# A change to a kernel

A Trainium2 kernel in raw Bass. Each change is traced through the code before it is run; then its result is given, and at the end why.

## The inputs

From the reference program:

~~~python
D_MODEL = 1024
BATCH = 1
SEQ = 512
DEPTH = 2
GRID_W = 64
CTX_LEN = 256
EPS = 1e-6
RET_HEADS = 8
RET_DV = D_MODEL // RET_HEADS
RET_DK = RET_DV // 2
RET_CHUNK = 128
ROPE_BASE = 10000.0
CONF_WIDTH = D_MODEL // 2
CONF_TAPS = 31
HY_WIDTH = D_MODEL // 2
HY_ORDER = 2
HY_SHORT_TAPS = 3
HY_BANDS = 16
HY_EMB = 2 * HY_BANDS + 1
HY_HIDDEN = 64
HY_DECAY_SHORT_PCT = 0.3
HY_DECAY_LONG_PCT = 1.5
HY_DECAY_TARGET = 1e-2
PEER_HEADS = 8
PEER_NKEYS = 128
PEER_EXPERTS = PEER_NKEYS * PEER_NKEYS
PEER_DKEY = D_MODEL // PEER_HEADS
PEER_TOPK = 16
PEER_TOKEN_BLOCK = 128
N_BRANCH = 3
OFF_Q = 0
OFF_K = OFF_Q + RET_HEADS * RET_DK
OFF_V = OFF_K + RET_HEADS * RET_DK
OFF_G = OFF_V + RET_HEADS * RET_DV
OFF_CONF = OFF_G + RET_HEADS * RET_DV
OFF_HY = OFF_CONF + 2 * CONF_WIDTH
OFF_GATE = OFF_HY + (HY_ORDER + 1) * HY_WIDTH
IN_COLS = OFF_GATE + N_BRANCH * D_MODEL
kernel_name = "hybrid_retention_conformer_hyena_peer_dit"
~~~

The reference program's inputs, by name, type and shape:

~~~text
x: float32 [1, 512, 1024]
c: float32 [1, 1024]
ctx: float32 [1, 256, 1024]
c_ctx: float32 [1024]
ada_w: float32 [2, 1024, 6144]
ada_b: float32 [2, 6144]
norm1_g: float32 [2, 1024]
norm2_g: float32 [2, 1024]
w_in: float32 [2, 1024, 8704]
ret_decay_logit: float32 [2, 2, 8]
ret_gn_g: float32 [2, 1024]
w_br_ret: float32 [2, 1024, 1024]
conf_dw_w: float32 [2, 31, 512]
conf_dw_b: float32 [2, 512]
conf_ln_g: float32 [2, 512]
conf_ln_b: float32 [2, 512]
w_br_conf: float32 [2, 512, 1024]
hy_short_w: float32 [2, 3, 1536]
hy_short_b: float32 [2, 1536]
hy_w1: float32 [2, 33, 64]
hy_b1: float32 [2, 64]
hy_freq: float32 [2, 64]
hy_w2: float32 [2, 64, 64]
hy_b2: float32 [2, 64]
hy_w3: float32 [2, 64, 2048]
hy_b3: float32 [2, 2048]
hy_bias: float32 [2, 2, 512]
w_br_hy: float32 [2, 512, 1024]
w_out: float32 [2, 1024, 1024]
peer_wq: float32 [2, 1024, 1024]
peer_keys: float32 [2, 8, 2, 128, 64]
peer_u: float32 [2, 16384, 1024]
peer_v: float32 [2, 16384, 1024]
final_g: float32 [1024]
~~~

## The kernel

This version passes the check below. Parts that the changes do not touch are left out, as marked.

~~~python
import math
from contextlib import ExitStack
import numpy as np
import concourse.bass as bass
from concourse import mybir
F32 = mybir.dt.float32
U32 = mybir.dt.uint32
F32R = mybir.dt.float32r
BF16 = mybir.dt.bfloat16
ALU = mybir.AluOpType
ACT = mybir.ActivationFunctionType
AX = mybir.AxisListType
ds = bass.ds
P = 128
D = 1024
KC = D // P
SEQ, CTX = 512, 256
DEPTH = 2
# ... lines 19 to 38 left out
        self.sem = stack.enter_context(nc.semaphore(name))
        self.base = 0
    def at(self, n):
        return n + self.base
    def add(self, n):
        self.base += n
def build(nc, xT, cT, ctxT, final_g, ada, mix, peer_u, peer_uv, peer_rows, peer_v, par, hw1, hw2, hw3, keys, k_mats, k_rope,
          k_dec, k_decc, k_feat_x, k_feat_c, k_win_x, k_win_c, k_dft_x, k_dft_c, out):
    stack = ExitStack()
    with stack:
        M0 = -(-(14208 + NPAR + 265) // 8) * 8
# ... lines 50 to 55 left out
        ctx_rows_d = nc.dram_tensor("ctx_rows_scratch", (2, P, D), F32, kind="Internal").ap()
        ctx_ids_d = nc.dram_tensor("ctx_ids_scratch", (2, P, P), U32, kind="Internal").ap()
# ... lines 58 to 62 left out
        bank_free = new("bank_free")
# ... lines 64 to 89 left out
        ctx_in, ctx_free, ctx_gelu = new("ctx_slots_loaded"), new("ctx_rows_free"), new("ctx_gelu_ready")
# ... lines 91 to 97 left out
        def area(at, *shape):
            n = int(np.prod(shape))
            v = flat(at, n)
            if len(shape) == 2:
                v = v.rearrange("p (a b) -> p a b", b=shape[1])
            if len(shape) == 3:
                v = v.rearrange("p (a b c) -> p a b c", b=shape[1], c=shape[2])
            return v
# ... lines 106 to 142 left out
        def v_block(l, i):
            return peer_uv[l * NK * P + i * P:l * NK * P + (i + 1) * P, D:2 * D]
# ... lines 145 to 149 left out
        def load_ahead(eng, n):
            at, j = place[0] + 4, 0
            ahead = order[at:at + n]
            while j < len(ahead):
                kind, l, first = ahead[j]
                whole = 4
                while ahead[j + whole - 1:j + whole + 1][1:] == [(kind, l, first + whole)]:
                    whole += 4
                if kind != "peer" and whole > 4:
                    with eng.Fori(0, whole // 4) as i:
                        for k in range(4):
                            eng.wait_ge(blocks_done.sem, blocks_done.at(4 * i + (j + k + 1)))
                            eng.dma_start(ring[:, k, :], tables[kind][l, ds(4 * i + (first + k), 1)].rearrange("o p n -> p (o n)"))\
# ... lines 163 to 168 left out
        def streamed(n, products):
            place[0] += n
            blocks_done.add(n)
            bank_free.add(products)
            for k in range(4):
                loaded[k].add(16 * n // 4)
        def pe_linear(pe, first, n, act, T):
            with pe.Fori(0, n // 4) as i:
                for k in range(4):
                    pe.wait_ge(loaded[k].sem, loaded[k].at(16 * i + (4 * first + 16)))
                    pe.wait_ge(bank_free.sem, bank_free.at(4 * i + (first + k + 1)))
# ... lines 180 to 186 left out
        def pe_products(pe, out, lhs, rhs, first, last):
            for j, (x, y) in enumerate(((0, 0), (0, 1), (1, 0))):
                done = pe.matmul(out, lhs[x], rhs[y], start=first and j == 0, stop=last and j == 2)
# ... lines 190 to 228 left out
        def pe_split_block(pe, hi2, first, n0, j, k, x, T):
            pe.wait_ge(block_lo.sem, block_lo.at(j + (n0 + k + 1)))
            pe.wait_ge(bank_free.sem, bank_free.at(j + (first + k + 1)))
            for kc in range(KC):
                c = slice(kc * P, (kc + 1) * P)
                last = pe_products(pe, ps[:, k, 0:T], (hi2[:, k % 2, c], ring_lo[:, k, c]),
                                   (x[0][:, kc, :], x[1][:, kc, :]), kc == 0, kc == KC - 1)
            last.then_inc(blocks_done.sem, 1)
        def pe_split_linear(pe, hi2, first, n0, n, x, T):
            with pe.Fori(0, n // 4) as i:
                for k in range(4):
                    pe_split_block(pe, hi2, first, n0, 4 * i, k, x, T)
        def pe_linear_after_norm(pe, hi2, n, x, T):
            for j in range(2, n):
                pe_split_block(pe, hi2, 0, 0, 4 * (j // 4), j % 4, x, T)
        ctx_weight = area(M0 + 38312, P)
        ctx_id = area(M0 + 38160, P).bitcast(U32)
        ctx_gate = area(M0 + 38032, P)
        ctx_h = area(M0 + 37008, D)
        ctx_out = area(8192, D)
        def gather_ctx(pool, table, bufs, first, end, freed=0):
            for q in range(end - first):
                if q >= len(bufs):
                    pool.wait_ge(ctx_free.sem, ctx_free.at(freed + q - len(bufs) + 1))
                pool.indirect_dma_start(bufs[q % len(bufs)], None, table,
                                        bass.IndirectOffsetOnAxis(ap=ctx_id[:, first + q:first + q + 1], axis=0))\
# ... lines 255 to 267 stand in the diff
                dve.drain()
                dve.scalar_tensor_tensor(ctx_out, x, ctx_weight[:, q:q + 1], ctx_out, ALU.mult, ALU.add).then_inc(ctx_free.sem, 1)
        def shares(total, parts, first=0):
            at = [first + total * n // parts for n in range(parts + 1)]
            return list(zip(at, at[1:]))
        def counted_ctx(bufs, n):
            for k in range(len(bufs)):
                ctx_rows_in[k].add(16 * len(range(k, n, len(bufs))))
            ctx_free.add(n)
        filter_in = [new("filter_weights_loaded"), new("filter_window_loaded"), new("filter_dft_loaded")]
        def load_filter_weights(sp, l):
            at = M0 + 33920
            sp.dma_start(area(at, HID)[0:EMB, :], hw1[l]).then_inc(filter_in[0].sem, 16)
            sp.dma_start(area(at + 64, HID)[0:HID, :], hw2[l]).then_inc(filter_in[0].sem, 16)
            sp.dma_start(area(at + 128, 2048)[0:HID + 1, :], hw3[l]).then_inc(filter_in[0].sem, 16)
        def load_filter_features(sp, s):
            T = T_OF[s]
            k_feat = k_feat_x if s == "X" else k_feat_c
            sp.dma_start(area(M0 + 36096 + (512 if s == "C" else 0), T)[0:EMB, :], k_feat).then_inc(filter_in[0].sem, 16)
        def load_filter_tables(sp, s):
            nt = T_OF[s] // P
            k_win, k_dft = (k_win_x, k_dft_x) if s == "X" else (k_win_c, k_dft_c)
            sp.dma_start(area(M0 + 4224, nt * 1024), k_win).then_inc(filter_in[1].sem, 16)
            sp.dma_start(area(M0 + 16512, nt * T_OF[s]), k_dft[0]).then_inc(filter_in[2].sem, 16)
        with nc.Block() as block:
# ... lines 293 to 307 left out
            def _(act):
                act.wait_ge(consts_in.sem, consts_in.at(80))
                act.activation(cs_sig, cs, ACT.Sigmoid).then_inc(act_a.sem, 1)
            @block.vector
            def _(dve):
                dve.memset(eps, EPS)
                dve.memset(lt[:, 0, :], 0.0).then_inc(bank_free.sem, 4)
                dve.wait_ge(act_a.sem, act_a.at(1))
                dve.tensor_tensor(cs, cs, cs_sig, ALU.mult)
# ... lines 317 to 355 left out
                def _(sp):
                    load_ahead(sp, 48)
                @block.tensor
                def _(pe):
                    with pe.Fori(0, 4) as i:
                        pe_ada(pe, 3 * i)
                @block.scalar
                def _(act):
                    with act.Fori(0, 4) as i:
                        act_ada(act, 3 * i)
                @block.vector
                def _(dve):
                    dve_ada(dve)
# ... lines 369 to 372 left out
                def _(sp):
                    sp.dma_start(pars, par[l]).then_inc(consts_in.sem, 16)
                @block.scalar
                def _(act):
                    act.wait_ge(dve_a.sem, dve_a.at(1))
                    act.activation(lt[:, 1, :], lt[:, 0, :], ACT.Exp).then_inc(act_a.sem, 1)
# ... lines 379 to 444 left out
                def _(sp):
                    if l == 0 and s == "X":
                        load_filter_tables(sp, s)
                    sp.wait_ge(spectrum_made.sem, spectrum_made.at(2 * nt))
                    for o in range(2):
                        sp.dma_start(spec_d[SEG[s], o, :, 0:nt * 1024], flat(a + 3072 + nt * 1024 * o, nt * 1024))\
                          .then_inc(store_done.sem, 16)
                    sp.wait_ge(store_done.sem, store_done.at(32))
# ... lines 453 to 589 left out
                def _(pe):
                    for kc in range(KC):
                        pe.wait_ge(act_a.sem, act_a.at(kc + 1))
                        last = pe.matmul(ps[:, 7, 0:T], mean_d, dst[:, kc, :], start=kc == 0, stop=kc == KC - 1)
                    last.then_inc(pe_a.sem, 1)
                @block.vector
                def _(dve):
                    dve.wait_ge(root_ready.sem, root_ready.at(1))
                    dve.reciprocal(rs, rs)
                    dve.drain()
                    for kc in range(KC):
                        dve.tensor_tensor(dst[:, kc, :], res[s][:, kc, :], rs, ALU.mult).then_inc(dve_a.sem, 1)
# ... lines 602 to 667 left out
            m = {"T": T, "nt": T // P}
            b = M0
            m["u"] = area(b, 8, T)
            m["qk"] = area(b + 4096, 8 * T)
            m["merged"] = area(b + 4096, 8, T)
            m["v"] = area(b + 8192, m["nt"], 1024)
            m["fwd"] = area(b + 8192, m["nt"], 2, T // 2)
            m["k_dft"] = k_dft_x if s == "X" else k_dft_c
            m["g"] = area(b + 12288, 8 * T)
            m["cp"] = area(b + 16384, 4, T + 2 * HALF)
            m["hc"] = area(b + 18552, 4, T)
            m["hp"] = area(b + 20600, 12, T + 2)
            m["hp_flat"] = flat(b + 20600, 6168)
            m["rest"] = r = b + 26768
            m["ret"] = b + 18552
            m["project_split"] = (split_tensor("pu_hi" + s, r, KC, T), split_tensor("pu_lo" + s, r + 4096, KC, T),
                                  split_tensor("p_ring_hi" + s, r + 8192, 2, 1024))
            m["merge_split"] = (split_tensor("mu_hi" + s, b + 8192, KC, T), split_tensor("mu_lo" + s, b + 12288, KC, T),
                                split_tensor("m_ring_hi" + s, b + 16384, 2, 1024))
            m["branch_split"] = (split_tensor("hc_hi" + s, r + 2048, 4, T), split_tensor("hc_lo" + s, b + 20600, 4, T),
                                 split_tensor("z_hi" + s, r + 4096, 4, T), split_tensor("z_lo" + s, b + 22648, 4, T))
            return m
        both = {s: places(s) for s in ("C", "X")}
        r = both["X"]["rest"]
# ... lines 692 to 697 stand in the diff
            total = 44 if full else 12
            off = 0 if full else 4
            tmp = area(m["ret"], 4, T)
            qk, v, g = m["qk"], m["v"], m["g"]
            u_hi, u_lo, hi2 = m["project_split"]
            head_sum = lt[:, 3:5, 0:nt]
            bufs = [area(M0 + 20600 + 1024 * k, D) for k in range(6)]
            late = [area(m["ret"] + 1024 * k, D) for k in range(2)]
# ... lines 706 to 714 stand in the diff
                    if beside:
                        sp.dma_start(ctx_id, ctx_ids_d[1]).then_inc(ctx_in.sem, 16)
                        if beside == "adds":
                            sp.dma_start(ctx_gate, ctx_gates_d[1]).then_inc(ctx_in.sem, 16)
                        else:
                            sp.dma_start(ctx_h, ctx_rows_d[1]).then_inc(ctx_in.sem, 16)
                    load_ahead(sp, total)
                if beside:
                    @block.gpsimd
# ... lines 724 to 731 stand in the diff
                    with pe.Fori(0, 2) as i:
                        for k in range(4):
                            pe.wait_ge(loaded[k].sem, loaded[k].at(16 * i + (4 * n_qk + 16)))
                            pe.wait_ge(bank_free.sem, bank_free.at(4 * i + (n_qk + k + 1)))
                            for tt in range(nt):
                                for kc in range(KC):
                                    last = pe.matmul(ps[:, k, tt * P:(tt + 1) * P], m["u"][:, kc, tt * P:(tt + 1) * P],
                                                     ring[:, k, kc * P:(kc + 1) * P], start=kc == 0, stop=kc == KC - 1)
                            last.then_inc(blocks_done.sem, 1)
                    if full:
                        pe_split_linear(pe, hi2, 16, 8, 28, (u_hi, u_lo), T)
                @block.scalar
                def _(act):
                    def rounder(first, n0):
                        return lambda j, k: act_round_block(act, hi2, j + first, n0, k)
                    def sigmoid(first):
                        def finish(i, k):
                            act.wait_ge(blocks_done.sem, blocks_done.at(4 * i + (first + k + 1)))
                            act.wait_ge(bank_free.sem, bank_free.at(4 * i + (first + k + 1)))
                            act.activation(tmp[:, k, :], ps[:, k, 0:T], ACT.Sigmoid).then_inc(gate_ready.sem, 1)
                        return finish
                    def nothing(i, k):
                        pass
                    if beside == "adds":
                        act.activation(ctx_weight, ctx_weight, ACT.Gelu_apprx_tanh).then_inc(ctx_gelu.sem, 1)
# ... lines 757 to 763 left out
                def _(dve):
                    def rest(n0):
                        return lambda j, k: dve_rest_block(dve, hi2, j + n0, k)
                    def keep_qk(i, k):
                        dve.wait_ge(blocks_done.sem, blocks_done.at(4 * i + (k + 1)))
                        dve.tensor_copy(qk[:, ds(4 * T * i + (off + k) * T, T)], ps[:, k, 0:T]).then_inc(bank_free.sem, 1)
                    def keep_v(i, k):
# ... lines 771 to 774 left out
                        dve.scalar_tensor_tensor(v[:, :, ds(4 * P * i + k * P, P)], head_sum[:, k % 2].unsqueeze(2).broadcast_to([P, nt, P]),
                                                 -1.0 / DV, x, ALU.mult, ALU.add).then_inc(bank_free.sem, 1)
                    def keep_g(i, k):
                        dve.wait_ge(gate_ready.sem, gate_ready.at(4 * i + (k + 1)))
                        dve.tensor_tensor(g[:, ds(4 * T * i + k * T, T)], ps[:, k, 0:T], tmp[:, k, :], ALU.mult)\
                           .then_inc(bank_free.sem, 1)
                    cp_flat = m["cp"].rearrange("p a b -> p (a b)")
                    cstep = T + 2 * HALF
                    def keep_glu(i, k):
                        if k % 2:
                            dve.wait_ge(gate_ready.sem, gate_ready.at(2 * i + (8 + (k + 1) // 2)))
                            dve.tensor_tensor(cp_flat[:, ds(2 * cstep * i + (k // 2) * cstep + HALF, T)],
                                              ps[:, k - 1, 0:T], tmp[:, k, :], ALU.mult).then_inc(bank_free.sem, 2)
                    hp_flat = m["hp"].rearrange("p a b -> p (a b)")
                    hstep = T + 2
                    def with_ctx(keep, first):
                        def finish(i, k):
                            keep(i, k)
                            at, end = parts_of[first + 4 * i + k]
                            work = ctx_adds if beside == "adds" else ctx_dots
                            if first < 32:
                                work(dve, bufs, 0, at, end)
                            else:
                                work(dve, late, EARLY, at, end, bufs)
                        return finish if beside else keep
                    def keep_hp(i, k):
                        dve.wait_ge(blocks_done.sem, blocks_done.at(4 * i + (32 + k + 1)))
                        dve.tensor_copy(hp_flat[:, ds(4 * hstep * i + k * hstep + 1, T)], ps[:, k, 0:T]).then_inc(bank_free.sem, 1)
                    if beside:
                        dve.wait_ge(ctx_in.sem, ctx_in.at(32))
                    if beside == "adds":
                        dve.memset(ctx_out, 0.0)
                        dve.wait_ge(ctx_gelu.sem, ctx_gelu.at(1))
                        dve.tensor_tensor(ctx_weight, ctx_weight, ctx_gate, ALU.mult)
                        dve.drain()
                    skewed_after_norm(n_qk, rest(0), with_ctx(keep_qk, 0))
                    if beside:
# ... lines 812 to 817 left out
                    if full:
                        dve.memset(m["cp"][:, :, 0:HALF], 0.0)
                        dve.memset(m["cp"][:, :, HALF + T:], 0.0)
                        skewed(dve, 8, rest(8), with_ctx(keep_g, 16), False, True, beside)
                        skewed(dve, 8, rest(16), with_ctx(keep_glu, 24), True, True, beside)
# ... lines 823 to 825 left out
                        skewed(dve, 12, rest(24), with_ctx(keep_hp, 32), True, False, beside)
# ... lines 827 to 832 left out
            if beside:
                ctx_in.add(32)
                counted_ctx(bufs, EARLY)
                counted_ctx(late, LATE)
            if beside == "adds":
# ... lines 838 to 847 left out
                def _(sp):
                    sp.dma_start(cos, k_rope[0]).then_inc(consts_in.sem, 16)
                    sp.dma_start(sin, k_rope[1]).then_inc(consts_in.sem, 16)
                @block.tensor
                def _(pe):
                    for n in range(8):
                        if n >= 2:
                            pe.wait_ge(dve_a.sem, dve_a.at(n - 1))
                        pe.matmul(ps[:, n % 2, :], rotate, qk[:, n * 512:(n + 1) * 512], start=True, stop=True)\
                          .then_inc(pe_a.sem, 1)
                @block.vector
                def _(dve):
                    dve.wait_ge(consts_in.sem, consts_in.at(32))
                    for n in range(8):
                        x = qk[:, n * 512:(n + 1) * 512]
                        dve.wait_ge(pe_a.sem, pe_a.at(n + 1))
                        dve.tensor_tensor(t[:, n % 2, :], ps[:, n % 2, :], sin, ALU.mult).then_inc(dve_a.sem, 1)
                        dve.tensor_tensor(x, x, cos, ALU.mult)
                        dve.drain()
                        dve.tensor_tensor(x, x, t[:, n % 2, :], ALU.add)
# ... lines 868 to 870 left out
        def stage_retention(s, m):
# ... lines 872 to 902 left out
            with nc.Block() as block:
                @block.sync
                def _(sp):
                    sp.dma_start(lag, k_dec).then_inc(consts_in.sem, 16)
                    sp.dma_start(decc.rearrange("p a b -> p (a b)"), k_decc).then_inc(consts_in.sem, 16)
# ... lines 908 to 1016 left out
                def _(dve):
                    def make_exponents(c, h):
                        head = 2 * c + h
                        dve.wait_ge(back_ready.sem, back_ready.at(head + 1))
                        table = tables[c % 2][h]
                        dve.scalar_tensor_tensor(table, lag, lg[:, head:head + 1], table, ALU.mult, ALU.min).then_inc(exponents.sem, 1)
# ... lines 1023 to 1099 left out
        def stage_conformer(s, m):
# ... lines 1101 to 1113 left out
            with nc.Block() as block:
                @block.sync
                def _(sp):
                    sp.dma_start(m["fwd"].rearrange("p a b c -> p (a b c)"), m["k_dft"][0]).then_inc(consts_in.sem, 16)
                    load_ahead(sp, 16)
                @block.tensor
                def _(pe):
                    def merge_block(i, k):
                        pe.wait_ge(loaded[k].sem, loaded[k].at(16 * i + 16))
                        pe.wait_ge(bank_free.sem, bank_free.at(4 * i + (k + 1)))
# ... lines 1124 to 1144 left out
                def _(act):
                    def gate(i, k):
                        act.wait_ge(blocks_done.sem, blocks_done.at(4 * i + (k + 1)))
                        act.wait_ge(bank_free.sem, bank_free.at(4 * i + (k + 1)))
# ... lines 1149 to 1165 left out
                def _(dve):
                    def merge(i, k):
                        dve.wait_ge(blocks_done.sem, blocks_done.at(4 * i + (k + 1)))
                        dve.wait_ge(gate_ready.sem, gate_ready.at(2 * i + (k + 1) // 2))
                        dve.tensor_tensor(mg[:, ds(2 * T * i + (k // 2) * T, T)], ps[:, k, 0:T], tmp[:, k - 1, :], ALU.mult)\
                           .then_inc(bank_free.sem, 2)
                    def taps(first, n):
                        for tap in range(n):
                            dve.drain()
                            for c in range(CT4):
                                dve.scalar_tensor_tensor(hc[:, c, :], cp_flat[:, ds(first + (tap + c * step), T)],
                                                         w[:, ds(first + (tap + c * TAPS), 1)], hc[:, c, :], ALU.mult, ALU.add)
# ... lines 1178 to 1215 left out
        def stage_hyena(s, m):
# ... lines 1217 to 1257 left out
                def _(sp):
                    sp.dma_start(m["hp_flat"][:, 0:nt * 1024], spec_d[SEG[s], 0, :, 0:nt * 1024]).then_inc(gates_in[0].sem, 16)
                    sp.dma_start(inv.rearrange("p a b c -> p (a b c)"), k_dft[1]).then_inc(consts_in.sem, 16)
                    sp.dma_start(spec[1][0], spec_d[SEG[s], 1, :, 0:2048]).then_inc(gates_in[1].sem, 16)
                    if ne > 1:
                        sp.wait_ge(spectrum_read.sem, spectrum_read.at(1))
                        sp.dma_start(spec[1][1], spec_d[SEG[s], 1, :, 2048:4096]).then_inc(gates_in[0].sem, 16)
# ... lines 1265 to 1353 left out
                            at = 2 * (u % 2) + c
                            dve.wait_ge(pe_c.sem, pe_c.at(2 * u + c + 1))
                            zc = z[:, at, :]
                            pairs = zc.rearrange("p (m q) -> p m q", q=2)
                            dve.scalar_tensor_tensor(pairs, pairs, bias[:, 4 * o + at:4 * o + at + 1],
                                                     ps[:, 2 + c, 0:T].rearrange("p (q m) -> p m q", q=2), ALU.mult, ALU.add)
                            dve.drain()
                            dve.tensor_tensor(zc, zc, hs[:, 4 * o + 4 + at, :], ALU.mult).then_inc(hyena_out.sem, 1)
                    for u in range(4):
                        combine(u, 0)
                        if u > 0:
                            finish(u - 1)
                        if ne > 1:
                            combine(u, 1)
                    finish(3)
            consts_in.add(16)
            gates_in[0].add(16 * ne)
            gates_in[1].add(16)
            pe_a.add(4)
            pe_b.add(4 * ne)
            pe_c.add(8)
            act_a.add(4)
            odd_out.add(4 * ne)
            spectrum_read.add(ne - 1)
# ... lines 1378 to 1395 stand in the diff
                        k, c, kind = n % 4, n // 3, n % 3
                        pe.wait_ge(block_lo.sem, block_lo.at(12 * i + (n + 1)))
                        w = (hi2[:, k % 2, :], ring_lo[:, k, :])
                        def product(bank, x, first):
                            for j in range(len(x[0])):
                                at = slice((first + j) * P, (first + j + 1) * P)
                                last = pe_products(pe, ps[:, bank, 0:T], [v[:, at] for v in w], [v[j] for v in x],
                                                   j == 0, j == len(x[0]) - 1)
                            return last
                        def chunks(hi, lo):
                            return [[v[:, j, :] for j in range(v.shape[1])] for v in (hi, lo)]
                        if kind < 2:
                            pe.wait_ge(bank_free.sem, bank_free.at(12 * i + (3 * c + 1)))
                            last = product(2 * (c % 2) + kind, chunks(u_hi, u_lo), 0)
                        else:
                            if c == 0 and n == 2:
                                pe.wait_ge(dve_a.sem, dve_a.at(3))
                            product(4 + 2 * (c % 2), chunks(hc_hi, hc_lo), 0)
                            last = product(5 + 2 * (c % 2), chunks(z_hi, z_lo), 4)
                        last.then_inc(blocks_done.sem, 1)
                    pe.wait_ge(dve_a.sem, dve_a.at(1))
                    with pe.Fori(0, 2) as i:
                        for n in range(12):
                            merge_block(i, n)
# ... lines 1420 to 1423 left out
                            c, kind = n // 3, n % 3
                            act.wait_ge(blocks_done.sem, blocks_done.at(12 * i + (n + 1)))
                            act.activation(tmp[:, 2 * (c % 2) + kind, :], ps[:, 2 * (c % 2) + kind, 0:T], ACT.Sigmoid)\
                               .then_inc(gate_ready.sem, 1)
                    act_round(act, m["u"], u_hi)
                    act_round_block(act, hi2, 0, 0, 0)
                    act_round(act, m["hc"], hc_hi)
                    act_round(act, z, z_hi)
                    for i in range(2):
                        for n in range(12):
                            if 12 * i + n < 23:
                                act_round_block(act, hi2, 12 * i, 0, n + 1)
                            gate(i, n)
                @block.vector
                def _(dve):
                    def merge(i, c):
                        dve.wait_ge(gate_ready.sem, gate_ready.at(8 * i + (2 * c + 2)))
                        dve.wait_ge(blocks_done.sem, blocks_done.at(12 * i + (3 * c + 3)))
                        for r in range(2):
                            dve.tensor_tensor(part[:, 2 * (c % 2) + r, :], ps[:, 4 + 2 * (c % 2) + r, 0:T], tmp[:, 2 * (c % 2) + r, :], ALU.mult)
                        dve.drain()
                        dve.tensor_tensor(part[:, 2 * (c % 2), :], part[:, 2 * (c % 2), :], part[:, 2 * (c % 2) + 1, :], ALU.add)
                        dve.drain()
                        x = mg[:, ds(4 * T * i + c * T, T)]
# ... lines 1448 to 1453 stand in the diff
                        for n in range(12):
                            if 12 * i + n < 23:
# ... lines 1456 to 1461 stand in the diff
            block_hi.add(24)
            block_lo.add(24)
            streamed(24, 24)
        def stage_linear(s, x, split, evacuate, after_norm=False):
            T = T_OF[s]
            x_hi, x_lo, hi2 = split
            with nc.Block() as block:
                @block.sync
                def _(sp):
                    load_ahead(sp, 8)
                @block.tensor
                def _(pe):
                    if after_norm:
                        pe_linear_after_norm(pe, hi2, 8, (x_hi, x_lo), T)
                    else:
                        pe.wait_ge(dve_a.sem, dve_a.at(1))
                        pe_split_linear(pe, hi2, 0, 0, 8, (x_hi, x_lo), T)
                @block.scalar
                def _(act):
                    if after_norm:
                        skewed_after_norm(8, lambda j, k: act_round_block(act, hi2, j, 0, k), lambda i, k: None)
                        return
                    act_round(act, x, x_hi)
                    skewed(act, 8, lambda j, k: act_round_block(act, hi2, j, 0, k), lambda i, k: None, False, False)
                @block.vector
                def _(dve):
                    def keep(i, k):
                        dve.wait_ge(blocks_done.sem, blocks_done.at(4 * i + (k + 1)))
                        evacuate(dve, i, k).then_inc(bank_free.sem, 1)
                    if after_norm:
                        skewed_after_norm(8, lambda j, k: dve_rest_block(dve, hi2, j, k), keep)
                        return
                    dve_rest(dve, x, x_hi, x_lo, 0)
                    skewed(dve, 8, lambda j, k: dve_rest_block(dve, hi2, j, k), keep, False, False)
# ... lines 1496 to 1498 left out
            block_hi.add(8)
            block_lo.add(8)
            streamed(8, 8)
        mod_flat = mod.rearrange("p a b -> p (a b)")
        def stage_out(s, m):
            T = T_OF[s]
            def add(dve, i, k):
                x = res_flat[s][:, ds(4 * T * i + k * T, T)]
                gate = mod_flat[:, ds(8 * i + (2 * (16 + k) + SEG[s]), 1)]
                return dve.scalar_tensor_tensor(x, ps[:, k, 0:T], gate, x, ALU.mult, ALU.add)
            stage_linear(s, m["merged"], m["merge_split"], add)
        def mixer(l, s):
            m = both[s]
            beside = None if s == "C" else "dots" if l < DEPTH - 1 else "adds"
            stage_norm_split(s, 0, m["u"], area(M0 + 8192, T_OF[s]), area(M0 + 8704, KC, T_OF[s]), m["project_split"])
            stage_project(s, m, True, beside)
            if beside == "adds":
                stage_merge_ctx()
                stage_norm_split("C", 0, late_ctx["u"], area(late_ctx["rest"], CTX), area(M0 + 18552, KC, CTX),
                                 late_ctx["project_split"])
                stage_project("C", late_ctx, False)
            if s == "X":
                stage_rope(m)
# ... lines 1522 to 1528 stand in the diff
        gate_half = [area(M0 + 12288 + 8192 * h, NK, 64) for h in range(2)]
        qp = area(M0 + 28672, 8 * SEQ)
        keys_sb = area(M0 + 32768, 8, 256)
        small = M0 + 34816
        DENSE = 3
        TD = DENSE * P
        GATHERED = {0: [("X", 3), ("C", 0)], 1: [("X", 3)]}
        row_id = [area(7808 + 128 * g, P).bitcast(U32) for g in range(2)]
        gate_in = area(M0 + 38144, P)
        ctx_ids = [area(M0 + 128 * t, P).bitcast(U32) for t in range(2)]
        ctx_gates = [area(M0 + 256 + 128 * t, P) for t in range(2)]
        ctx_turned = area(M0 + 1024, 2, D)
        def slot_gate(l):
            g = len(GATHERED[l])
            return area(M0 + 37888, P, g)
        def stage_select(l, s, with_ada):
            T = T_OF[s]
            dense = DENSE if s == "X" else 0
            gathered = [3] if s == "X" else [0, 1]
            nt = dense + len(gathered)
            CHUNKS = 32
            top = area(small + 1024, 8, 2, TOPK)
            top_i = area(small + 1280, 8, 2, TOPK)
# ... lines 1552 to 1576 left out
            with nc.Block() as block:
                @block.sync
                def _(sp):
# ... lines 1580 to 1584 left out
                    def load(n, first, end):
                        for k in range(first, end):
# ... lines 1587 to 1695 left out
                def _(dve):
                    def hots(t, first, end):
                        if t < 0 or t >= dense:
                            return
                        if t == dense - 1:
                            first, end = (min(CHUNKS, -(-3 * n // 2)) for n in (first, end))
                        for n in range(first, end):
# ... lines 1703 to 1850 left out
        h_rows = [area(M0 + 18176 + 1024 * g, D) for g in range(2)]
        o_rows = [area(M0 + 21248 + 1024 * g, D) for g in range(2)]
        slot_a, slot_g, slot_w = (area(M0 + 25344 + 16 * n, 16) for n in range(3))
        zeros = area(M0 + 25472, 512)
        rows = [area(M0 + 2048 * q, 2 * D) for q in range(6)]
        dense_rows = [area(M0 + 1024 * q, D) for q in range(DENSE)]
# ... lines 1857 to 1860 left out
        def stage_park():
            x = ht["C"]
            with nc.Block() as block:
                @block.tensor
                def _(pe):
                    for t in range(2):
                        for kc in range(KC):
                            last = pe.transpose(ps[:, 2 * t + kc // 4, (kc % 4) * P:(kc % 4 + 1) * P], x[:, kc, P * t:P * t + P], ident)
                        last.then_inc(pe_a.sem, 1)
                @block.scalar
                def _(act):
                    for t in range(2):
                        act.wait_ge(pe_a.sem, pe_a.at(t + 1))
                        act.activation(ctx_turned[:, t, :], ps[:, 2 * t:2 * t + 2, :].rearrange("p a b -> p (a b)"), ACT.Copy)\
                           .then_inc(act_a.sem, 1)
                @block.sync
                def _(sp):
                    for t in range(2):
                        sp.dma_start(ctx_ids_d[t], ctx_ids[t]).then_inc(store_done.sem, 16)
                        sp.dma_start(ctx_gates_d[t], ctx_gates[t]).then_inc(store_done.sem, 16)
                    for t in range(2):
                        sp.wait_ge(act_a.sem, act_a.at(t + 1))
                        sp.dma_start(ctx_rows_d[t], ctx_turned[:, t, :]).then_inc(store_done.sem, 16)
                    sp.wait_ge(store_done.sem, store_done.at(96))
# ... lines 1885 to 1887 left out
        def stage_split(l):
            two = len(GATHERED[l]) == 2
            with nc.Block() as block:
                if two:
                    @block.sync
                    def _(sp):
                        sp.dma_start(row_id[1], ctx_ids_d[0]).then_inc(ctx_in.sem, 16)
                        sp.dma_start(gate_in, ctx_gates_d[0]).then_inc(ctx_in.sem, 16)
                        for half in range(2):
                            sp.wait_ge(gate_stored[half].sem, gate_stored[half].at(0))
                        sp.dma_start(h_rows[1], ctx_rows_d[0]).then_inc(ctx_in.sem, 16)
                        sp.wait_ge(ctx_in.sem, ctx_in.at(48))
                @block.scalar
                def _(act):
                    for kc in range(KC):
                        act.activation(h_hi[:, kc, :], ht["X"][:, kc, 0:TD], ACT.Copy).then_inc(act_a.sem, 1)
                    for half in range(2):
                        act.wait_ge(gate_stored[half].sem, gate_stored[half].at(0))
                    act.wait_ge(pe_a.sem, pe_a.at(1))
                    act.activation(h_rows[0], ps[:, 0:2, :].rearrange("p a b -> p (a b)"), ACT.Copy)
                @block.tensor
                def _(pe):
                    for kc in range(KC):
                        last = pe.transpose(ps[:, kc // 4, (kc % 4) * P:(kc % 4 + 1) * P], ht["X"][:, kc, TD:SEQ], ident)
                    last.then_inc(pe_a.sem, 1)
                @block.vector
                def _(dve):
                    for half in range(2):
                        dve.wait_ge(gate_stored[half].sem, gate_stored[half].at(0))
                    dve.memset(zeros, 0.0)
                    for g in range(len(GATHERED[l])):
                        dve.memset(o_rows[g], 0.0)
                    if two:
                        dve.wait_ge(ctx_in.sem, ctx_in.at(48))
                        dve.tensor_copy(slot_gate(l)[:, :, 1], gate_in)
                    for kc in range(KC):
                        dve.wait_ge(act_a.sem, act_a.at(kc + 1))
                        dve.tensor_tensor(h_lo[:, kc, :], ht["X"][:, kc, 0:TD], h_hi[:, kc, :].bitcast(F32), ALU.subtract)
            act_a.add(KC)
            pe_a.add(1)
            if two:
                ctx_in.add(48)
        def stage_experts(l):
# ... lines 1931 to 1947 left out
            with nc.Block() as block:
                @block.sync
                def _(sp):
# ... lines 1951 to 1953 left out
                    def step(b, k):
                        if at_most(b, k, NK - 3):
                            load_u(b, k + 3)
                        if past(b, k, 1) and at_most(b, k, NK - 1):
                            sp.wait_ge(o_done.sem, o_done.at(b + k))
                            sp.dma_start(ring[:, 2 + (k + 1) % 2, :], peer_uv[ds((b + (l * NK + k + 1)) * P, P), D:2 * D])\
# ... lines 1960 to 1980 left out
                def _(pool):
                    for q in range(NK * G):
                        if q >= NBUF:
                            pool.wait_ge(rows_free.sem, rows_free.at(q - NBUF + 1))
                        pool.indirect_dma_start(rows[q % NBUF], None, peer_uv,
                                                bass.IndirectOffsetOnAxis(ap=row_id[q % G][:, q // G:q // G + 1], axis=0))\
                            .then_inc(rows_in[q % NBUF].sem, 16)
                @block.tensor
                def _(pe):
# ... lines 1990 to 1998 left out
                    def outputs(b, k, end):
                        pe.wait_ge(v_split.sem, v_split.at(b + (k + 1)))
                        pe.wait_ge(w_ready.sem, w_ready.at(b + (k + 1)))
                        for q in range(DENSE):
                            t = slice(q * P, (q + 1) * P)
                            for half in range(2):
                                c = slice(half * 512, half * 512 + 512)
                                last = pe_products(pe, ps[:, 2 * q + half, :], (w_hi[:, k % 2, t], w_lo[:, k % 2, t]),
                                                   (v_ring_hi[:, k % 2, c], ring_lo[:, 2 + k % 2, c]), False, end)
# ... lines 2008 to 2056 left out
                def _(dve):
# ... lines 2058 to 2078 left out
                    def dots(b, k):
                        for g in range(G):
# ... lines 2081 to 2083 left out
                            last = dve.tensor_tensor_reduce(rows[row_of(k, g)][:, 0:D], rows[row_of(k, g)][:, 0:D], h_rows[g], 1.0, 0.0, ALU.mult, ALU.add,
                                                            slot_a[:, G * k + g:G * k + g + 1])
                        last.then_inc(dots_ready.sem, 1)
                    def add_rows(b, k):
# ... lines 2088 to 2092 left out
                        for g in range(G):
                            dve.scalar_tensor_tensor(o_rows[g], rows[row_of(k, g)][:, D:2 * D], slot_w[:, G * k + g:G * k + g + 1],
                                                     o_rows[g], ALU.mult, ALU.add).then_inc(rows_free.sem, 1)
                    def step(b, k):
                        if at_most(b, k, NK - 1):
                            weigh(b, k + 1)
                        dots(b, k)
# ... lines 2100 to 2130 left out
                    def _(sp):
                        load_filter_weights(sp, l + 1)
                        load_filter_features(sp, "X")
                        load_filter_tables(sp, "X")
                @block.scalar
                def _(act):
                    for q in range(DENSE):
                        act.activation(dense_rows[q], ps[:, 2 * q:2 * q + 2, :].rearrange("p a b -> p (a b)"), ACT.Copy)\
                           .then_inc(act_a.sem, 1)
                @block.tensor
                def _(pe):
                    pe.wait_ge(act_a.sem, act_a.at(DENSE))
                    for n, (s, tiles) in enumerate(parts):
                        for kc in range(KC):
                            if n > 0:
                                pe.wait_ge(dve_a.sem, dve_a.at(KC * (n - 1) + kc + 1))
                            for t, x in enumerate(tiles):
                                last = pe.transpose(ps[:, kc, t * P:(t + 1) * P], x[:, kc * P:(kc + 1) * P], ident)
                            last.then_inc(pe_a.sem, 1)
                @block.vector
                def _(dve):
                    for n, (s, tiles) in enumerate(parts):
                        for kc in range(KC):
                            dve.wait_ge(pe_a.sem, pe_a.at(KC * n + kc + 1))
                            x = res[s][:, kc, 0:P * len(tiles)]
                            dve.scalar_tensor_tensor(x, ps[:, kc, 0:P * len(tiles)], mod[:, 40 + kc, SEG[s]:SEG[s] + 1], x,
                                                     ALU.mult, ALU.add).then_inc(dve_a.sem, 1)
                    if l < DEPTH - 1:
                        dve.tensor_copy(late_gate, mod[:, 40:48, SEG["C"]])
# ... lines 2160 to 2165 left out
                def _(pe):
                    for kc in range(KC):
                        pe.transpose(ps[:, kc, 0:P], ctx_out[:, kc * P:(kc + 1) * P], ident).then_inc(pe_a.sem, 1)
                @block.vector
                def _(dve):
                    for kc in range(KC):
                        dve.wait_ge(pe_a.sem, pe_a.at(kc + 1))
                        x = res["C"][:, kc, P:CTX]
                        dve.scalar_tensor_tensor(x, ps[:, kc, 0:P], late_gate[:, kc:kc + 1], x, ALU.mult, ALU.add)
# ... lines 2175 to 2204 left out
            def _(sp):
                sp.dma_start(out, m["u"].rearrange("p a b -> p (a b)")).then_inc(store_done.sem, 16)
                sp.wait_ge(store_done.sem, store_done.at(16))
# ... lines 2208 to 2216 left out
def _constants():
# ... lines 2218 to 2223 left out
    mats[:, 2], mats[:, 3], mats[:, 4], mats[:, 5] = 1.0 / D, 1.0 / CW, 1.0 / DV, 1.0
# ... lines 2225 to 2254 left out
def kernel(x, c, ctx, c_ctx, ada_w, ada_b, norm1_g, norm2_g, w_in, ret_decay_logit, ret_gn_g, w_br_ret, conf_dw_w,
# ... lines 2256 to 2291 left out
    arrays = {
# ... lines 2293 to 2295 left out
        "peer_u": A(peer_u).reshape(DEPTH, NK, P, KC, P).transpose(0, 1, 4, 3, 2).reshape(DEPTH, NK, P, D),
        "peer_uv": np.concatenate([A(peer_u), A(peer_v)], 2).reshape(DEPTH * NK * P, 2 * D),
        "peer_rows": A(peer_u).reshape(DEPTH * NK * P, D), "peer_v": A(peer_v).reshape(DEPTH * NK * P, D), "par": np.stack(par),
# ... lines 2299 to 2312 left out
    return np.ascontiguousarray(got.reshape(P, KC, SEQ).transpose(2, 1, 0).reshape(1, SEQ, D))
~~~

## The check

Each version is built for the chip and then run in the instruction-level simulator with its race detector on. The run must end, and the outputs must be finite and agree with the reference within bounds. A version can fail by a data race, a semaphore race, a deadlock, NaN or inf, wrong values, a read of memory that it has not written, or a refusal by the build. The simulator fills memory that was never written with NaN and refuses most reads of bytes that still belong to an earlier tile.

## Change 1, to the kernel above

~~~diff
--- before.py
+++ after.py
@@ -255,13 +255,13 @@
                     .then_inc(ctx_rows_in[q % len(bufs)].sem, 16)
         def rows_landed(dve, bufs, start, q, before):
             k = (q - start) % len(bufs)
-            turns = (q - start) // len(bufs) + 1 + len(range(k, start, len(before or bufs)))
+            turns = (q - start) // len(bufs) + 1 + (len(range(k, start, len(before))) if before else 0)
             dve.wait_ge(ctx_rows_in[k].sem, ctx_rows_in[k].at(16 * turns))
             return bufs[k]
-        def ctx_dots(dve, bufs, start, first, end, before=None):
+        def ctx_dots(dve, bufs, start, first, end, before=None, h=ctx_h):
             for q in range(first, end):
                 x = rows_landed(dve, bufs, start, q, before)
-                dve.tensor_tensor_reduce(x, x, ctx_h, 1.0, 0.0, ALU.mult, ALU.add, ctx_weight[:, q:q + 1]).then_inc(ctx_free.sem, 1)
+                dve.tensor_tensor_reduce(x, x, h, 1.0, 0.0, ALU.mult, ALU.add, ctx_weight[:, q:q + 1]).then_inc(ctx_free.sem, 1)
         def ctx_adds(dve, bufs, start, first, end, before=None):
             for q in range(first, end):
                 x = rows_landed(dve, bufs, start, q, before)
@@ -692,6 +692,7 @@
         late_ctx = dict(both["C"], u=area(r, 8, CTX), qk=area(r + 8192, 8 * CTX), rest=r + 10240, v=area(M0 + 18552, 2, 1024),
                         project_split=(split_tensor("pu_hi_late", r + 2048, KC, CTX), split_tensor("pu_lo_late", r + 4096, KC, CTX),
                                        split_tensor("p_ring_hi_late", r + 6144, 2, 1024)))
+        PROJECT_DOTS = 80
         def stage_project(s, m, full, beside=None):
             T, nt = m["T"], m["nt"]
             n_qk = 8 if full else 4
@@ -706,9 +707,12 @@
             if beside == "adds":
                 late = [area(6144, D), area(7168, D)] + late
             table = peer_v if beside == "adds" else peer_rows
-            LATE = 30 if beside == "adds" else 14
-            EARLY = P - LATE
-            parts_of = shares(24, 8) + shares(40, 8, 24) + shares(24, 8, 64) + shares(EARLY - 88, 8, 88) + shares(LATE, 12, EARLY)
+            LATE = 30 if beside == "adds" else 0
+            EARLY = P - LATE if beside == "adds" else PROJECT_DOTS
+            if beside == "adds":
+                parts_of = shares(24, 8) + shares(40, 8, 24) + shares(24, 8, 64) + shares(EARLY - 88, 8, 88) + shares(LATE, 12, EARLY)
+            else:
+                parts_of = shares(20, 8) + shares(40, 8, 20) + shares(PROJECT_DOTS - 60, 16, 60) + 12 * [(0, 0)]
             with nc.Block() as block:
                 @block.sync
                 def _(sp):
@@ -724,8 +728,9 @@
                     def _(pool):
                         pool.wait_ge(ctx_in.sem, ctx_in.at(32))
                         gather_ctx(pool, table, bufs, 0, EARLY)
-                        pool.wait_ge(bank_free.sem, bank_free.at(32 + (5 if beside == "adds" else 4)))
-                        gather_ctx(pool, table, late, EARLY, P, EARLY)
+                        if LATE:
+                            pool.wait_ge(bank_free.sem, bank_free.at(32 + 5))
+                            gather_ctx(pool, table, late, EARLY, P, EARLY)
                 @block.tensor
                 def _(pe):
                     pe_linear_after_norm(pe, hi2, n_qk, (u_hi, u_lo), T)
@@ -1378,18 +1383,29 @@
             dve_b.add(4 * ne)
             dve_c.add(4)
             hyena_out.add(8)
-        def stage_merge_others(s, m):
+        def stage_merge_others(s, m, beside=False):
             T = m["T"]
             z = area(m["rest"], 12, T)[:, 0:4, :]
             tmp = area(m["rest"] + 6144, 4, T)
             part = area(m["rest"] + 8192, 4, T)
             mg = m["merged"].rearrange("p a t -> p (a t)")
             u_hi, u_lo, hi2 = m["merge_split"]
+            bufs = [area(6144, D), area(7168, D), area(M0 + 24696, D), area(M0 + 25720, D)]
+            late_h = area(8192, D)
+            dots_of = shares(P - PROJECT_DOTS, 24, PROJECT_DOTS)
             hc_hi, hc_lo, z_hi, z_lo = m["branch_split"]
             with nc.Block() as block:
                 @block.sync
                 def _(sp):
+                    if beside:
+                        sp.dma_start(ctx_id, ctx_ids_d[1]).then_inc(ctx_in.sem, 16)
+                        sp.dma_start(late_h, ctx_rows_d[1]).then_inc(ctx_in.sem, 16)
                     load_ahead(sp, 24)
+                if beside:
+                    @block.gpsimd
+                    def _(pool):
+                        pool.wait_ge(ctx_in.sem, ctx_in.at(32))
+                        gather_ctx(pool, peer_rows, bufs, PROJECT_DOTS, P)
                 @block.tensor
                 def _(pe):
                     def merge_block(i, n):
@@ -1448,6 +1464,8 @@
                         dve.tensor_tensor(x, x, part[:, 2 * (c % 2), :], ALU.add).then_inc(bank_free.sem, 3)
                     dve_rest(dve, m["u"], u_hi, u_lo, 0)
                     dve_rest_block(dve, hi2, 0, 0)
+                    if beside:
+                        dve.wait_ge(ctx_in.sem, ctx_in.at(32))
                     dve_rest(dve, m["hc"], hc_hi, hc_lo, 8)
                     dve_rest(dve, z, z_hi, z_lo, 12)
                     for i in range(2):
@@ -1456,6 +1474,11 @@
                                 dve_rest_block(dve, hi2, 12 * i, n + 1)
                             if n % 3 == 2:
                                 merge(i, n // 3)
+                            if beside:
+                                ctx_dots(dve, bufs, PROJECT_DOTS, *dots_of[12 * i + n], h=late_h)
+            if beside:
+                ctx_in.add(32)
+                counted_ctx(bufs, P - PROJECT_DOTS)
             gate_ready.add(16)
             act_a.add(16)
             dve_a.add(3)
@@ -1522,7 +1545,7 @@
             stage_retention(s, m)
             stage_conformer(s, m)
             stage_hyena(s, m)
-            stage_merge_others(s, m)
+            stage_merge_others(s, m, beside == "dots")
             stage_out(s, m)
         TOK = SEQ + CTX
         ht = {"X": area(M0, KC, SEQ), "C": area(M0 + 4096, KC, CTX)}
~~~

### Trace

1. The hunks, in order.
- `rows_landed`: the term counting a preceding buffer set becomes 0 when `before` is None. It affects the waits on `ctx_rows_in[k]`.
- `ctx_dots`: the row operand becomes parameter `h`, with default `ctx_h`.
- `PROJECT_DOTS = 80` is added.
- `stage_project`: for "dots", `LATE` is 0, `EARLY` is 80, and `parts_of` is rebuilt. "adds" keeps its figures.
- Pool in `stage_project`: the late gather, and its wait on `bank_free`, run only if `LATE`.
- `stage_merge_others`: new `beside`, four row buffers, `late_h`, `dots_of`, two SP loads and a Pool gather of columns 80 to 127.
- DVE in that stage: a wait on `ctx_in`, then dots after each of the 24 blocks; counter bases are advanced afterwards.
- `mixer` passes `beside == "dots"`.

2. Share table in `stage_project` for "dots". `shares(20, 8)` covers 0..20, `shares(40, 8, 20)` covers 20..60, and `shares(80 - 60, 16, 60)` covers 60..80. Twelve `(0, 0)` entries follow, so the length is 8+8+16+12 = 44. The printed indices are `first + 4 * i + k` with `first` 0, 16, 24 and 32; the V call lies in left-out lines. Part 31 is the sixteenth of its set: start 60 + 20*15//16 = 78, end 80. All 80 dots therefore fall in parts 0..31. Parts 32..43 call `work(dve, late, EARLY, 0, 0, bufs)`, whose range is empty. Every column 0..79 is issued once.

3. Do the project gathers match? Pool calls `gather_ctx(pool, table, bufs, 0, 80)` with six buffers. Gather 6 waits `ctx_free.at(1)`, gather 79 waits `at(74)`; dots deliver 80 increments. For q = 0, turns is 1; for q = 79, k = 1 and turns is 13 + 1 = 14. Buffer 1 gets gathers 1, 7, ..., 79, which is 14. `counted_ctx(bufs, 80)` adds 16*14 for k = 0 and 1 and 16*13 for k = 2 to 5, and 80 to `ctx_free`. `counted_ctx(late, 0)` adds zero. The bases agree with the values reached.

4. The bufs lie at M0+20600 to M0+26744, inside `hp`. Can `keep_hp` overwrite a row still in use? The last dot is in part 31 and `keep_hp` begins at part 32 on the same DVE queue. Each dot has waited for its row's full 16, so no gather remains in flight. The last dot precedes `keep_hp` in DVE program order, which alone does not order the two accesses; a wait or an explicit drain between them is needed, and the three lines between the loops are left out. The removed `bank_free` wait guarded only the late gather into `m["ret"]`, which no longer happens for "dots".

5. "adds": `LATE` 30 and `EARLY` 98 give the former table. With `before=bufs`, `len(range(k, 98, 6))` is the former count. With `before` None and `start` 0, the former term was `len(range(k, 0, 6))` = 0. Nothing changes there.

6. Why the new zero matters: in the merge, `start` is 80 and `before` is None, with bases already advanced. For q = 80, k = 0 and turns = 1. For q = 103, k = 3 and turns = 5 + 1 = 6. For q = 127, k = 3 and turns = 11 + 1 = 12. Each of four buffers gets 48/4 = 12 gathers. The old term would have added 20 and hung; the new one gives exact values.

7. Merge gather: Pool waits `ctx_in.at(32)`, which both SP loads must complete to reach. Does sharing one semaphore mislead? The wait is for the total of both 16s, and the Trainium skill's DMA page says the full count means all data landed, so no partial sum satisfies it. DVE has its own `ctx_in.at(32)` before its first dot, covering `late_h`. Then `ctx_in.add(32)` matches.

8. Merge recycling: gather 4 waits `ctx_free.at(1)`, that is, dot 80, the reader of slot 0. Gather 47 waits `at(44)`, dot 123, which used slot 3; 47 % 4 = 3. `counted_ctx(bufs, 48)` adds 16*12 per slot and 48. A slot never has two gathers outstanding, so `ctx_rows_in[k]` has one incrementing DMA at a time.

9. `dots_of` is 48 over 24, two each: (80, 82), a middle (104, 106) at block 12, and last (126, 128). The enclosing loop is `for i in range(2)`, so the index is a Python integer. Deadlock? DVE blocks only on gathers, which block only on loads and earlier dots; SP issues those loads before `load_ahead`, so none of its ring waits precede them. No cycle forms with PE or ScalarE.

10. Space in the merge at T = 512, offsets from M0: `u` 0..4096, `merged` to 8192, `mu_hi` to 12288, `mu_lo` to 16384, `m_ring_hi` to 18432, `hc` 18552..20600, `hc_lo` 20600..22648, `z_lo` 22648..24696. The buffers take 24696..25720 and 25720..26744; `rest` begins at 26768. `z`, `hc_hi`, `z_hi`, `tmp` and `part` fill 26768..37008. `ctx_id` is 38160..38288 and `ctx_weight` 38312..38440. Nothing overlaps.

11. Do the absolute addresses 6144, 7168 and 8192 collide? In the layer-1 project, 6144..8192 serve as rows and `ctx_out` occupies 8192..9216, while `ring`, `ring_lo` and `mod` are live in both stages. So those persistent tensors lie elsewhere. `row_id` at 7808 belongs to the selection and expert stages. A tensor live only in layer 0 through the merge would have to be in left-out lines; the printed merge operands show none. Fresh bytes are all written by DMA before reading.

12. Does `ctx_weight` 0..79 survive rope to hyena? The old version wrote all columns in project and used them in layer 1, so these bytes already outlived every intervening stage, and the merge as well. `ctx_id` need not survive, since it is reloaded from `ctx_ids_d[1]`. `ctx_rows_d[1]` was stored by `stage_park`, which waits for 96.

13. Operand legality: the dot reads two SBUF inputs with the same start partition and writes SBUF, so neither the PSUM limits nor the VectorE quadrant hazard of the Trainium skill's VectorE page arises. The gather is issued from Pool with SBUF destinations. The dots' DVE neighbours, `merge` and `dve_rest_block`, touch none of the rows, `late_h` or `ctx_weight`.

14. Weighing: no fault follows from the printed lines. The riskiest access is the gather into 6144..8192 with `late_h` at 8192, closed as far as printed by `late = [area(6144, D), area(7168, D)] + late` and `ctx_out = area(8192, D)` beside the same persistent tensors. The residual risk is a hidden layer-0 occupant of those bytes. The forecast is a pass.

Verdict before the run: it passes the check (chance of passing: 85 in 100).

### Result

The version passed the check. It also gave the right result on a Trainium2 chip.

## Why change 1 passed

A near version deadlocked:

~~~text
DeadlockException: Deadlock detected!
simulate(): machine quiescent with 17 timeline(s) still parked — deadlock:
  core 0 I-26135: parked on SemWait { wait: SyncWait { sync_type: semaphore, id: 104, ant_name: Some("blocks_done"), wait_mode: sem_ge_reg, wait_value: None, wait_reg: Some("SP_tmp_8632") }, receive_overhead_ns: 0 }
  core 0 I-8671: parked on SemWait { wait: SyncWait { sync_type: semaphore, id: 163, ant_name: Some("ctx_rows_free"), wait_mode: sem_ge_imm, wait_value: Some(81), wait_reg: None }, receive_overhead_ns: 8 }
[cut]
~~~

From that version to this one:

~~~diff
--- before.py
+++ after.py
@@ -256,5 +256,5 @@
         def rows_landed(dve, bufs, start, q, before):
             k = (q - start) % len(bufs)
-            turns = (q - start) // len(bufs) + 1 + len(range(k, start, len(before or bufs)))
+            turns = (q - start) // len(bufs) + 1 + (len(range(k, start, len(before))) if before else 0)
             dve.wait_ge(ctx_rows_in[k].sem, ctx_rows_in[k].at(16 * turns))
             return bufs[k]
~~~

The riskiest place is the wait in `rows_landed`, because the merge stage calls it with `start` 80 and no preceding buffer set. The kept line is `(len(range(k, start, len(before))) if before else 0)`. The first dot (q = 80, k = 0) then waits for 16 × 1 above the base, which the first gather supplies. The last (q = 127, k = 3) waits for 16 × 12, and each of four slots receives 12 gathers.

The near version had `len(before or bufs)`. With four buffers it added `len(range(k, 80, 4))` = 20 turns, so the first dot waited for 16 × 21 above the base, where the semaphore had received only 16 since the base was advanced. In the merge stage only dots increment `ctx_free`, so Pool could issue four gathers and then stopped at `ctx_free.at(1)`. The project stage had added 80 to that base, which gives the message's `ctx_rows_free` wait for 81. The `blocks_done` wait on SP is likely a consequence, as the stalled DVE stops serving the blocks that `load_ahead` follows. The visible message does not print the DVE's own wait.

The rule comes from the code: a wait must not count again, above the base, increments already folded into it, and `counted_ctx` had already advanced the base for the earlier gathers. Both the simulator and the chip ran the passing version correctly.

The trace in hindsight. The forecast was right. Step 6 decided it: turns 1, 6 and 12, and "The old term would have added 20 and hung", which the near version's deadlock confirms. Steps 3 and 8 recount correctly: 80 project dots, 14 or 13 gathers per slot, then 12 per slot in the merge.

One sentence of step 9 is too broad: "DVE blocks only on gathers" holds only for the dots' row waits, since DVE also waits on `ctx_in`, and `merge` waits on `gate_ready` and `blocks_done`. The conclusion that no cycle forms still held in the run. Step 2 noted that the V call is left out, and step 4 the lines between the loops. Step 11 inferred the placement of persistent tensors from the layer-1 use of 6144 to 9216, since their addresses are not printed; the passing runs showed no damage from a hidden occupant of those bytes.

To carry over. When a helper that computes semaphore targets is reused with a nonzero start index, separate increments already folded into the base from those still to come, and compare the first wait with what the producer can issue before it blocks.
